# A change to a kernel

A Trainium2 kernel in raw Bass. Each change is traced through the code before it is run; then its result is given, and at the end why.

## The inputs

From the reference program:

~~~python
D_MODEL = 1024
BATCH = 1
SEQ = 256
DEPTH = 1
HEAD_DIM = 64
A_GROUPS = 4
A_WIDTH = A_GROUPS * HEAD_DIM
CHUNK = 128
B_HEADS = 6
B_WIDTH = B_HEADS * HEAD_DIM
DIL_PAIRS = ((128, 1), (512, 4), (2048, 16))
C_HEADS_PER_GROUP = 2
C_GROUPS = len(DIL_PAIRS)
C_HEADS = C_GROUPS * C_HEADS_PER_GROUP
C_WIDTH = C_HEADS * HEAD_DIM
C_DILATIONS = tuple(d for (w, d) in DIL_PAIRS for _ in range(C_HEADS_PER_GROUP))
N_OFFSETS = DIL_PAIRS[0][0] // DIL_PAIRS[0][1] + 1
MIX_WIDTH = A_WIDTH + B_WIDTH + C_WIDTH
IN_WIDTH = 2 * A_WIDTH + 3 * B_WIDTH + 3 * C_WIDTH
Q_BLOCK = 128
D_FF = 2816
CONV_WIDTH = 3
ROPE_THETA = 10000.0
EPS = 1e-6
N_MOD = 6
DEPTH_2 = 2
GRID_W = 64
N_HEADS = 16
N_KV_HEADS = 4
HEAD_DIM_2 = D_MODEL // N_HEADS
GROUP = N_HEADS // N_KV_HEADS
ATTN_QKV = N_HEADS * HEAD_DIM_2 + 2 * N_KV_HEADS * HEAD_DIM_2
GLA_HEADS = 4
GLA_DK = D_MODEL // 2 // GLA_HEADS
GLA_DV = D_MODEL // GLA_HEADS
GLA_QK = GLA_HEADS * GLA_DK
GLA_V = GLA_HEADS * GLA_DV
def setup_inputs(seed=0):
    out = dict(first_inputs(seed))
    for name, value in second_inputs(seed + 1).items():
        if name != "x":
            out[name + "_2"] = value
    return out
def setup_inputs(seed=0):
    import zlib
    import numpy as np
    out = dict(_drawn_inputs(seed))
    spreads = {}
    factors = {'g_sgu': 3.627,
     'conv_b': 2.971,
     'attn_q_norm_2': 8.0,
     'attn_k_norm_2': 6.744,
     'gla_b_gate_2': 3.091,
     'gla_out_norm_2': 3.114}
    for name, (base, spread) in spreads.items():
        noise = np.random.default_rng([zlib.crc32(name.encode()), seed]).standard_normal(out[name].shape)
        drawn = base * np.exp(spread * noise) if base else spread * noise
        out[name] = __import__('jax').numpy.asarray(drawn.astype(out[name].dtype))
    for name, factor in factors.items():
        out[name] = (out[name] * factor).astype(out[name].dtype)
    return out
~~~

## The kernel

This version passes the check below. Parts that the changes do not touch are left out, as marked.

~~~python
from contextlib import ExitStack
import numpy as np
import concourse.bass as bass
from concourse import mybir
ALU = mybir.AluOpType
ACT = mybir.ActivationFunctionType
AX = mybir.AxisListType
F32 = mybir.dt.float32
F32R = mybir.dt.float32r
P = 128
D = 1024
S = 256
KT = D // P
TT = S // P
HD = 64
# ... lines 16 to 23 left out
SP3 = 3 * P
# ... lines 25 to 55 left out
def constants():
# ... lines 57 to 66 left out
    win = []
    for dil in (1, 4, 16):
        for qb, width in ((0, P), (1, S)):
            back = (qb * P + r)[:, None] - np.arange(width)[None, :]
            ok = (back >= 0) & (back % dil == 0) & (back <= 128 * dil)
            win.append(np.where(ok, 0.0, -1e30))
    out["window"] = np.concatenate(win, 1)
# ... lines 74 to 81 left out
    out["head_mean"] = (k // HD == q // HD) / HD
    out["head_pick"] = (r[:, None] // HD == np.arange(2)[None, :]) / HD
    out["after"], out["twice"] = np.tile(k > q, (1, TT)), np.tile(1.0 + (k == q), (1, TT))
    out["scan_fwd"] = np.broadcast_to(t % P != 0, (P, S))
    out["scan_bwd"] = np.broadcast_to(t % P != P - 1, (P, S))
    inv = (f(10000.0) ** (-np.arange(0, HD, 2, dtype=f) / f(HD))).astype(f)
# ... lines 88 to 118 left out
def schedule():
    ada = [("ada", p, q) for p in range(2, 5) for q in range(4)]
    s = [("setup",), ("ada", 1, 0), ("ada", 1, 1), ("turn_x",), ("rows", 1), ("ada", 1, 2), ("ada", 1, 3),
         ("ada", 0, 0), ("root", 0), ("mod", 1), ("gains", 0), ("ada", 0, 1), ("ada", 0, 2), ("normed", 0), ("ada", 0, 3), ("mod", 0),
         ("scaled", 0)]
    extra = {0: [("angles",)], 1: [("rope", 0), ("rope", 1)], 2: [("rope", 2), ("rope", 3)], 3: [("rope", 4), ("rope", 5), ("w_sp",)],
             4: [("win_a", 0), ("win_a", 1), ("rows", 2), ("rows", 3), ("rows", 4)],
             5: [("win_a", 2)],
             6: [("win_a", 3), ("stick_a", 0), ("stick_a", 1)],
             7: [("win_a", 4), ("v_norm",), ("stick_b", 0), ("stick_b", 1), ("stick_a", 2)],
             8: [("win_a", 5), ("stick_a", 3), ("stick_b", 2)],
             9: [("win_b",), ("stick_a", 4), ("gate_mix",), ("stick_b", 3), ("stick_a", 5)],
             10: [("stick_b", 4), ("stick_b", 5), ("win_c", 0), ("win_c", 1), ("split", 1, 0), ("split", 1, 1),
                  ("stick_c", 0), ("win_c", 2), ("win_c", 3), ("win_d", 0), ("stick_c", 1), ("split", 1, 2),
                  ("win_c", 4), ("win_c", 5), ("win_d", 1), ("split", 1, 3), ("stick_c", 2), ("mod", 3),
                  ("win_d", 2), ("split", 1, 4), ("split", 1, 5), ("split", 1, 6), ("split", 1, 7)]}
    extra[5].append(("mod", 2))
    for n in range(11):
        s.append(("in", n))
        s += [ada.pop(0)] if n > 0 else []
        s += extra.get(n, [])
# ... lines 140 to 195 left out
def build(nc, a, out, known):
    marks, banks, counts, sems = {}, {}, {}, {}
    ctx = ExitStack()
    with ctx:
        def sb(name, shape, dt=F32):
            return ctx.enter_context(nc.sbuf_tensor(name, shape, dt))
# ... lines 202 to 205 left out
        def mark(name, *event, by=1):
            counts[name] = counts.get(name, 0) + by
            assert (name, *event) not in marks, (name, event)
            marks[(name, *event)] = (name, counts[name])
            return sem(name), by
# ... lines 211 to 213 left out
        def at(*event):
            name, value = (event[0], 1) if known is None else known[0][event]
            return sem(name), value
# ... lines 217 to 233 left out
        work = sb("work", [P, 8, S])
# ... lines 235 to 251 left out
        def area(first, n):
            return arena[:, first * S:(first + n) * S].rearrange("p (n s) -> p n s", s=S)
# ... lines 254 to 256 left out
        def evacuated(*job):
            name = "act_read" if known is not None and ("act_read", *job) in known[0] else "dve_read"
            return at(name, *job)
        def take(pe, *job):
            b = ring["set"][ring["n"] % len(ring["set"])]
            ring["n"] += 1
            if b in ring["last"]:
                pe.wait_ge(*evacuated(*ring["last"][b]))
            ring["last"][b] = job
            banks[job] = b
            return psum[b]
# ... lines 268 to 276 stand in the diff
        b_sp_b = arena[:, 45 * S:46 * S].rearrange("p (m s) -> p m s", m=2)
        def stick(h):
            if h < 4:
                return arena[:, 21 * S + h * SP3:21 * S + (h + 1) * SP3]
            return work[:, 6 * (h - 4):6 * (h - 4) + 2, :].rearrange("p n s -> p (n s)")[:, 0:SP3]
        def win_p(h):
            return arena[:, 36 * S + h * SP3:36 * S + (h + 1) * SP3]
        def win_pt(h):
            return arena[:, 27 * S + h * SP3:27 * S + (h + 1) * SP3]
        ff_g, ff_v, ff_s = area(0, 2), area(2, 2), area(4, 2)
        aq, ak, v2 = area(6, 8), area(14, 2), area(16, 2)
        att_p = area(22, 8).rearrange("p (b q) s -> p b q s", b=4)
        att_pt = area(30, 8).rearrange("p (b q) s -> p b q s", b=4)
        squares_g, spare, k_sq = area(22, 8), area(46, 2), area(20, 2)
        qx, q_sq, turned = area(38, 4), area(42, 2), area(44, 2)
        k_x, k_rms = area(18, 2), area(0, 2)
        gq, gk, gr, z_t = area(6, 4), area(10, 4), area(22, 8), area(30, 1)
        gv = arena[:, 14 * S:22 * S].rearrange("p (t c) -> p t c", t=TT)
        qe = area(31, 8).rearrange("p (h n) s -> p h n s", n=2)
        ke = area(39, 8).rearrange("p (h n) s -> p h n s", n=2)
        pair = area(0, 4).rearrange("p (b t) s -> p b t s", b=2)
        gla_sq, mid = work[:, 4:8, :], small[:, 0:4].rearrange("p (n t) -> p n t", n=2)
        g_last = ada[:, 1, :]
        w_gate = ada[96:128, 0, :].rearrange("p (n e) -> p n e", n=2)
        x_rows = work[:, :, :].rearrange("p n s -> p (n s)").rearrange("p (t c) -> p t c", t=TT)
# ... lines 302 to 311 left out
        block = ctx.enter_context(nc.Block())
        @block.sync
        def _(sp):
# ... lines 315 to 318 left out
            def sources(key):
# ... lines 320 to 333 left out
                if kind == "qkv":
# ... lines 335 to 338 left out
                    return [(P * j + HD * e, column_chunk(w, c0 + S * e + HD * j, HD)) for j in range(2) for e in range(2)], KT
# ... lines 340 to 347 left out
            def load_rows(j):
                at_row = 0
                for name, n in ROWS[j].items():
                    if name in ("q_norm", "k_norm"):
                        g = a[f"attn_{name}_2"]
                        for e in range(2):
                            sp.dma_start(rows[at_row:at_row + 1, j, e * HD:(e + 1) * HD], g)\
# ... lines 355 to 381 left out
            for n, key in enumerate(STREAM):
# ... lines 383 to 391 left out
                if key[0] == "wo":
                    w = a["attn_w_o_2"][0][:, key[1] * S:(key[1] + 1) * S]
                    w = w.rearrange("(t e j p) c -> t e p j c", t=2, e=2, j=4)
                    for t, e in ((0, 0), (0, 1), (1, 0), (1, 1)):
                        event = (n,) if (t, e) == (1, 1) else (n, "part", t, e)
                        sp.dma_start(wview(raw, slot, KT)[HD * e:HD * e + HD, 4 * t:4 * t + 4, :], w[t, e])\
# ... lines 398 to 401 left out
                    dst = wview(raw, slot, kt)[:, :, c0:c0 + src.shape[2]]
                    event = (n,) if j == len(parts) - 1 else (n, "part", j)
                    sp.dma_start(dst, src).then_inc(*mark(f"raw_landed{slot}", *event, by=16))
            for t in range(TT):
                for half in range(2):
                    r = slice(512 * half, 512 * half + 512)
                    sp.wait_ge(*at("y_rows", t, half))
# ... lines 409 to 418 stand in the diff
            def weights_upto(n):
                while done["hi"] <= min(n, len(SPLITS) - 1):
                    m = done["hi"]
                    r = LOAD_OF[SPLITS[m]]
                    act.wait_ge(*landed(r))
                    if m >= SPLIT_SLOTS:
                        act.wait_ge(*at("chunk_used", m - SPLIT_SLOTS))
                    act.activation(halved(w_hi, m % SPLIT_SLOTS, SPLITS[m]), halved(raw, r % RAW_SLOTS, SPLITS[m]),
                                   ACT.Copy).then_inc(*mark("w_hi", m))
# ... lines 428 to 430 left out
            def high(idx, k, src, func=ACT.Copy, **kw):
# ... lines 432 to 437 left out
            def unscaled(i):
                for k in range(KT):
                    act.wait_ge(*at("x_new", X_OF_NORM[i], k))
                    high(SET_OF_NORM[i], k, x_t[:, k, :], ACT.Identity, scale=norm_gain(i)[:, k:k + 1])
            def squares(i, n):
                for k in (2 * n, 2 * n + 1):
                    act.wait_ge(*at("x_new", X_OF_NORM.get(i, i), k))
                    if i == 3:
                        act.activation(squares_g[:, k, :], x_t[:, k, :], ACT.Square, scale=col("g_final", k))\
                            .then_inc(*mark("square", i, k))
                    else:
                        act.activation(work[:, k, :], x_t[:, k, :], ACT.Square).then_inc(*mark("square", i, k))
            def sums():
                act.wait_ge(*at("job", "sum", 2))
                act.activation(rstd[:, :], bank("sum", 2)[:, 0:S], ACT.Ln, scale=1.0 / D, bias=cst("eps"))\
                    .then_inc(*mark("log_first", 0))
                act.wait_ge(*at("log_first", 0))
                act.activation(spare[:, 0, :], rstd[:, :], ACT.Exp, scale=-1.0).then_inc(*mark("first_squared", 0))
                act.wait_ge(*at("dve_read", "sum", 2))
                act.activation(spare[:, 0, :], spare[:, 1, :], ACT.Ln, scale=1.0 / D, bias=cst("eps"))\
                    .then_inc(*mark("log_second", 0))
                act.wait_ge(*at("log_both", 0))
                act.activation(rstd_x[:, :], spare[:, 1, :], ACT.Exp, scale=-0.5).then_inc(*mark("rstd_both", 3))
                act.activation(rstd[:, :], rstd[:, :], ACT.Exp, scale=-0.5).then_inc(*mark("first_rstd", 0))
            def total(i):
                act.wait_ge(*at("job", "sum", i))
                dst = rstd
                act.activation(dst[:, :], bank("sum", i)[:, 0:S], ACT.Sqrt, scale=1.0 / D, bias=cst("eps"))\
                    .then_inc(*mark("act_read", "sum", i))
            def copy(job, dst, func=ACT.Copy, **kw):
                act.wait_ge(*at("job", *job))
                act.activation(dst, bank(*job)[:, 0:S], func, **kw).then_inc(*mark("act_read", *job))
# ... lines 470 to 476 left out
            def ada_sums(p, q):
                if q == 3:
# ... lines 479 to 481 left out
                    act.activation(ada[:, p % 2, 0:512], bank("ada", p)[:, :], ACT.Copy).then_inc(*mark("act_read", "ada", p))
            def turn_x():
                for j in range(4):
                    act.wait_ge(*at("job", "x", j))
                    act.activation(x_t[:, 2 * j:2 * j + 2, :], bank("x", j)[:, :].rearrange("p (k s) -> p k s", k=2),
                                   ACT.Copy).then_inc(*mark("act_read", "x", j))
                    for k in (2 * j, 2 * j + 1):
                        same(("x_new", 0, k), ("act_read", "x", j))
# ... lines 490 to 493 left out
            def root(i):
                if i == 0:
                    act.wait_ge(*at("x_new", 0, KT - 1))
                for k in range(KT):
                    act.wait_ge(*at("x_new", i, k))
                    act.activation(work[:, k, :], x_t[:, k, :], ACT.Square).then_inc(*mark("square", i, k))
                copy(("sum", i), rstd[:, :], ACT.Sqrt, scale=1.0 / D, bias=cst("eps"))
# ... lines 501 to 508 left out
            def take_in(n):
                ahead(("in", n))
                for m in range(2):
                    job = ("in", n, m)
                    t = 2 * n + m
                    if n < 3:
                        copy(job, cqk[:, t, :], scale=0.125 if t < 3 else 1.0)
                    elif n == IN_U:
                        act.wait_ge(*at("job", "w_sp", 0))
                        copy(job, u_t[:, m, :], ACT.Gelu_apprx_tanh)
# ... lines 519 to 530 stand in the diff
                        copy(job, vals[:, m, (n - 8) * S:(n - 7) * S])
            def v_norm():
                act.wait_ge(*at("v_sum", 0))
                act.activation(small[:, 8:16], small[:, 0:8], ACT.Sqrt, scale=1.0 / HD, bias=cst("eps"))\
                    .then_inc(*mark("v_root", 0))
            def stick_a(h):
                act.wait_ge(*at("job", "stick", h))
                if h in (0, 2):
                    act.preload_act_table_set("natural_log_exp_and_others")
                act.activation(stick(h), bank("stick", h)[:, 0:SP3], ACT.Abs).then_inc(*mark("stick_act", h, 0))
                act.wait_ge(*at("stick_act", h, 0))
                act.activation(stick(h), stick(h), ACT.Exp, scale=-1.0).then_inc(*mark("stick_act", h, 1))
                act.wait_ge(*at("stick_act", h, 1))
                act.activation(stick(h), stick(h), ACT.Ln, bias=cst("one")).then_inc(*mark("stick_act", h, 2))
            def stick_b(h):
                act.wait_ge(*at("stick_tail", h))
                act.activation(stick(h), bank("stick", h)[:, 0:SP3], ACT.Exp).then_inc(*mark("act_read", "stick", h))
            def win_a(h):
                act.wait_ge(*at("win_max", h))
                for q in range(TT):
                    pr = win_p(h)[:, 0:P] if q == 0 else win_p(h)[:, P:SP3]
                    act.activation(pr, pr, ACT.Exp, bias=small[:, 32 + 2 * h + q:33 + 2 * h + q],
                                   accum_out=small[:, 48 + 2 * h + q:49 + 2 * h + q]).then_inc(*mark("win_exp", h, q))
            def win_b():
                act.wait_ge(*at("win_rel", 0))
                act.activation(small[:, 64:76], small[:, 64:76], ACT.Exp).then_inc(*mark("win_factor", 0))
            def win_c(h):
                act.wait_ge(*at("job", "win_t", h))
                act.activation(win_pt(h), bank("win_t", h)[:, 0:SP3], ACT.Copy).then_inc(*mark("act_read", "win_t", h))
# ... lines 560 to 565 left out
            def ff_up(i):
                ahead(("gate", i))
                for f in range(2):
# ... lines 569 to 571 left out
                    act.activation(ff_g[:, f, :], bank("gate", i, f)[:, 0:S], ACT.Identity,
                                   scale=col("conv_w2", 2 * i + f), bias=col("conv_b", 2 * i + f))\
                        .then_inc(*mark("ff_newest", "gate", i, f))
                ahead(("val", i))
                for f in range(2):
# ... lines 577 to 579 left out
                    act.activation(ff_v[:, f, :], bank("val", i, f)[:, 0:S], ACT.Identity,
                                   scale=col("conv_w2", 22 + 2 * i + f), bias=col("conv_b", 22 + 2 * i + f))\
# ... lines 582 to 584 left out
                for f in range(2):
# ... lines 586 to 588 left out
                    act.activation(a_hi[:, 2 * (i % 2) + f, :], ff_v[:, f, :], ACT.Copy)\
# ... lines 590 to 595 left out
            def q_a(t):
# ... lines 597 to 601 left out
                act.activation(qx[:, t % 4, :], bank(*job)[:, 0:S], ACT.Identity, scale=small[:, 120:121])\
# ... lines 603 to 605 left out
                act.activation(q_sq[:, t % 2, :], bank(*job)[:, 0:S], ACT.Square).then_inc(*mark("act_read", *job))
# ... lines 607 to 609 left out
            def k_b(t):
                act.wait_ge(*at("job", "k_mean", t))
                act.activation(k_rms[:, t, :], bank("k_mean", t)[:, 0:S], ACT.Ln, bias=cst("eps"))\
                    .then_inc(*mark("act_read", "k_mean", t))
                act.wait_ge(*at("act_read", "k_mean", t))
                act.activation(k_rms[:, t, :], k_rms[:, t, :], ACT.Exp, scale=-0.5).then_inc(*mark("k_rstd", t))
# ... lines 616 to 619 left out
            def q_scale(c):
# ... lines 621 to 624 left out
                act.activation(f, f, ACT.Exp, scale=-0.5).then_inc(*mark("q_factor", c))
            def att_a(t):
# ... lines 627 to 629 left out
                for n in range(2):
                    for q in range(TT):
                        j = TT * n + q
                        act.activation(att_p[:, 2 * (t % 2) + n, q, :], bank("att", t, n)[:, q * S:(q + 1) * S], ACT.Exp,
                                       scale=q_mean[:, q, 2 * t + n:2 * t + n + 1], bias=pair_small(t, 1)[:, j:j + 1],
                                       accum_out=pair_small(t, 2)[:, j:j + 1])\
                            .then_inc(*(mark("act_read", "att", t, n) if q else mark("att_exp", t, n)))
            def att_b(t):
                for n in range(2):
# ... lines 639 to 641 left out
                    act.activation(att_pt[:, 2 * (t % 2) + n, :, :],
                                   bank("att_t", t, n)[:, :].rearrange("p (k s) -> p k s", k=TT), ACT.Copy)\
                        .then_inc(*mark("act_read", "att_t", t, n))
# ... lines 645 to 675 left out
            def gate(h):
# ... lines 677 to 685 left out
                act.activation(work[:, 0:2, :], work[:, 0:2, :], ACT.Exp, scale=-1.0).then_inc(*mark("gate_exp", h))
                act.wait_ge(*at("gate_exp", h))
                act.activation(work[:, 0:2, :], work[:, 0:2, :], ACT.Ln, bias=cst("one")).then_inc(*mark("gate_ln", h))
                act.wait_ge(*at("gate_sum", h, 1))
                act.activation(mid[:, :, :] if h == 0 else small[:, 4 * h:4 * h + 4].rearrange("p (n t) -> p n t", n=2),
                               work[:, 4:6, HD - 1::P], ACT.Exp, scale=1.0 / 16).then_inc(*mark("gate_mid", h))
                act.wait_ge(*at("gate_rel", h))
                act.activation(qe[:, h, :, :], work[:, 6:8, :], ACT.Exp, scale=1.0 / 16).then_inc(*mark("decay", h, 0))
                act.activation(ke[:, h, :, :], work[:, 6:8, :], ACT.Exp, scale=-1.0 / 16).then_inc(*mark("decay", h, 1))
            def mix(h):
# ... lines 696 to 698 left out
                act.activation(pair[:, h % 2, :, :], bank("pair_fwd", h)[:, :].rearrange("p (t s) -> p t s", t=TT),
                               ACT.Copy).then_inc(*mark("act_read", "pair_fwd", h))
# ... lines 701 to 707 left out
            def head_root(h):
                act.wait_ge(*at("job", "gla_sum", h))
                act.activation(work[:, h, :], bank("gla_sum", h)[:, 0:S], ACT.Sqrt, scale=1.0 / S, bias=cst("eps"))\
                    .then_inc(*mark("act_read", "gla_sum", h))
            def finish():
                for half in range(2):
                    for t in range(TT):
                        act.wait_ge(*at("job", "turned", t, half))
                        act.activation(work[:, 4 * t + 2 * half:4 * t + 2 * half + 2, :],
                                       bank("turned", t, half)[:, :].rearrange("p (n s) -> p n s", n=2), ACT.Square,
                                       accum_out=small[:, 64 + 2 * half + t:65 + 2 * half + t])\
                            .then_inc(*mark("last_square", t, half))
# ... lines 720 to 734 left out
        def _(dve):
# ... lines 736 to 776 left out
            def sums():
# ... lines 778 to 781 left out
                dve.tensor_tensor(spare[:, 1, :], spare[:, 0, :], rstd[:, :], ALU.add).then_inc(*mark("log_both", 0))
            def total(i):
                dve.wait_ge(*at("act_read", "sum", i))
# ... lines 785 to 802 left out
            def angles():
# ... lines 804 to 813 left out
                dve.tensor_scalar(angle[:, 5, :], angle[:, 5, :], -MAGIC, None, ALU.add).then_inc(*mark("reduce", 3))
                for j, part in enumerate(TWO_PI):
                    dve.wait_ge(*at("reduce", 3 + j))
                    dve.scalar_tensor_tensor(out=angle[:, 4, :], in0=angle[:, 5, :], scalar=-part,
                                             in1=angle[:, 4, :], op0=ALU.mult, op1=ALU.add)\
# ... lines 819 to 825 left out
                dve.tensor_scalar(angle[:, 3, :], angle[:, 3, :], -1.0, float(np.pi / 2), ALU.mult, ALU.add)\
# ... lines 827 to 833 left out
            def modulation(p):
                dve.wait_ge(*at("job", "mod", p))
                dve.wait_ge(*at("cols", 1))
                dve.tensor_tensor(mod[:, KT * p:KT * p + KT].rearrange("p (h b) -> p b h", h=2),
                                  bank("mod", p)[:, 0:KT].rearrange("p (b h) -> p b h", h=2),
                                  col("b_ada", KT * p, KT).rearrange("p (h b) -> p b h", h=2),
                                  ALU.add).then_inc(*mark("dve_read", "mod", p))
            def gains(n):
                if n == 0:
                    dve.wait_ge(*at("dve_read", "mod", 1))
                    dve.scalar_tensor_tensor(out=gain[:, 0, :], in0=mod[:, 8:16], scalar=1.0, in1=col("g_mix", 0, KT),
                                             op0=ALU.add, op1=ALU.mult).then_inc(*mark("gains", 0))
                elif n == 1:
                    dve.wait_ge(*at("dve_read", "mod", 2))
                    dve.tensor_scalar(gain[:, 2, :], mod[:, 16:24], 1.0, None, ALU.add).then_inc(*mark("gains", 1))
                elif n == 2:
                    dve.wait_ge(*at("dve_read", "mod", 4))
                    dve.scalar_tensor_tensor(out=gain[:, 1, :], in0=mod[:, 32:40], scalar=1.0,
                                             in1=col("g_ffn", 0, KT), op0=ALU.add, op1=ALU.mult)\
                        .then_inc(*mark("gains", 2))
                else:
                    dve.wait_ge(*at("dve_read", "mod", 5))
                    dve.tensor_scalar(gain[:, 3, :], mod[:, 40:48], 1.0, None, ALU.add).then_inc(*mark("gains", 3))
                    dve.wait_ge(*at("gains", 3))
            def root(i):
                dve.wait_ge(*at("act_read", "sum", i))
# ... lines 860 to 869 left out
            def scaled(i):
# ... lines 871 to 873 left out
                for k in range(KT + 1):
                    if k < KT and i > 0:
                        normed(i, k)
                    if k > 0:
                        m = 24 * i + k - 1
                        dve.wait_ge(*at("high", SET_OF_NORM[i], k - 1))
                        dve.scalar_tensor_tensor(out=h_lo[:, k - 1, :], in0=y_t[:, k - 1, :], scalar=mod[:, m:m + 1],
                                                 in1=h_hi[:, k - 1, :].bitcast(F32), op0=ALU.add, op1=ALU.subtract)\
                            .then_inc(*mark("low", SET_OF_NORM[i], k - 1))
            def rope(t):
                dve.wait_ge(*at("job", "rope", t))
                dve.wait_ge(*at("sine", 1))
                if t == 0:
                    dve.wait_ge(*at("square", 0, KT - 1))
                    dve.wait_ge(*at("job", "sum", 0))
                else:
                    dve.wait_ge(*at("roped", t - 1, 2))
                dve.tensor_tensor(work[:, 0, :], cqk[:, t, :], angle[:, 1, :], ALU.mult).then_inc(*mark("roped", t, 0))
# ... lines 892 to 906 stand in the diff
                dve.tensor_tensor(sq, v_tok, v_tok, ALU.mult).then_inc(*mark("v_square", 0))
                dve.wait_ge(*at("v_square", 0))
                dve.tensor_reduce(small[:, 0:8], sq.rearrange("p t (g c) -> p (t g) c", c=HD), AX.X, ALU.add)\
                    .then_inc(*mark("v_sum", 0))
                dve.wait_ge(*at("v_root", 0))
                dve.reciprocal(small[:, 8:16], small[:, 8:16]).then_inc(*mark("v_rstd", 0))
                dve.wait_ge(*at("v_rstd", 0))
                dve.tensor_tensor(v_nrm.rearrange("p t (g c) -> p (t g) c", c=HD),
                                  v_tok.rearrange("p t (g c) -> p (t g) c", c=HD),
                                  small[:, 8:16].rearrange("p (n o) -> p n o", o=1).broadcast_to([P, 8, HD]), ALU.mult)\
                    .then_inc(*mark("v_normed", 0))
            def gate_mix():
                dve.wait_ge(*at("b_sp_landed", 3))
                for m in range(2):
                    dve.wait_ge(*at("job", "gated", m))
                    if m == 0:
                        dve.wait_ge(*at("low", 0, KT - 1))
                        dve.wait_ge(*at("act_read", "in", IN_U, 1))
                    dve.scalar_tensor_tensor(out=blocks3(work[:, 4 + m, :]), in0=blocks3(bank("gated", m)[:, 0:S]),
                                             scalar=col("g_sgu", m),
                                             in1=b_sp_b[:, m:m + 1, :].broadcast_to([P, TT, P]),
                                             op0=ALU.mult, op1=ALU.add).then_inc(*mark("dve_read", "gated", m))
                    dve.wait_ge(*at("dve_read", "gated", m))
                    dve.tensor_tensor(y_t[:, m, :], work[:, 4 + m, :], u_t[:, m, :], ALU.mult)\
# ... lines 931 to 935 left out
            def stick_a(h):
                dve.wait_ge(*at("stick_act", h, 2))
                dve.scalar_tensor_tensor(out=stick(h), in0=bank("stick", h)[:, 0:SP3], scalar=0.0, in1=stick(h),
                                         op0=ALU.max, op1=ALU.add).then_inc(*mark("stick_soft", h))
                dve.wait_ge(*at("stick_soft", h))
                dve.tensor_tensor(diag(stick(h)), diag(stick(h)), before(), ALU.mult).then_inc(*mark("stick_masked", h))
            def stick_b(h):
                dve.wait_ge(*at("act_read", "stick", h))
                dve.scalar_tensor_tensor(out=diag(stick(h)), in0=diag(stick(h)), scalar=1.0, in1=before(),
                                         op0=ALU.min, op1=ALU.mult).then_inc(*mark("stick_weight", h))
            def stick_c(m):
                dve.wait_ge(*at("job", "stick_o", m))
                dve.tensor_copy(y_t[:, 2 + m, :], bank("stick_o", m)[:, 0:S]).then_inc(*mark("dve_read", "stick_o", m))
                same(("full", 1, 2 + m), ("dve_read", "stick_o", m))
            def win_a(h):
                dve.wait_ge(*at("job", "win", h))
                o = CONST_AT["window"][0] + (h // 2) * SP3
                dve.tensor_tensor(win_p(h), bank("win", h)[:, 0:SP3], const[:, o:o + SP3], ALU.add)\
                    .then_inc(*mark("dve_read", "win", h))
                dve.wait_ge(*at("dve_read", "win", h))
                dve.tensor_reduce(small[:, 16 + 2 * h:17 + 2 * h], win_p(h)[:, 0:P], AX.X, ALU.max)\
                    .then_inc(*mark("win_red", h, 0))
                dve.tensor_reduce(small[:, 17 + 2 * h:18 + 2 * h], win_p(h)[:, P:SP3], AX.X, ALU.max)\
# ... lines 959 to 962 left out
            def win_b():
# ... lines 964 to 975 left out
                dve.tensor_reduce(tot, tmp.rearrange("p (g x) -> p x g", g=3), AX.X, ALU.add)\
# ... lines 977 to 987 left out
            def win_d(m):
                dve.wait_ge(*at("job", "win_o", m))
                dve.tensor_copy(y_t[:, 5 + m, :], bank("win_o", m)[:, 0:S]).then_inc(*mark("dve_read", "win_o", m))
# ... lines 991 to 1077 left out
            def turn(dst, src, job, event):
# ... lines 1079 to 1085 left out
                dve.tensor_tensor(dst, turned[:, 0, :], turned[:, 1, :], ALU.add).then_inc(*mark(*event))
            def q_b(t):
                dve.wait_ge(*at("job", "axial", t))
                dve.wait_ge(*at("r_eps", 1))
                for j in range(TT):
                    dve.tensor_scalar(q_mean[:, j, 2 * t:2 * t + 2], bank("axial", t)[:, S + 2 * j:S + 2 * j + 2],
                                      r_eps[:, TT + j:TT + j + 1], None, ALU.add).then_inc(*mark("q_mean", t, j))
# ... lines 1093 to 1106 left out
            def att_a(t):
                if t >= 2:
                    dve.wait_ge(*at("act_read", "att", t - 2, 1))
# ... lines 1110 to 1120 left out
            def att_scale(t):
                dve.wait_ge(*at("act_read", "att", t, 1))
# ... lines 1123 to 1156 left out
            def gate(h):
# ... lines 1158 to 1171 left out
                dve.tensor_tensor_scan(work[:, 5, ::-1], cst("scan_bwd")[:, ::-1], work[:, 3, ::-1], 0.0,
                                       ALU.mult, ALU.add).then_inc(*mark("gate_sum", h, 1))
# ... lines 1174 to 1200 left out
            def mix(h):
                dst = pair[:, h % 2, :, :].rearrange("p t s -> p (t s)").rearrange("p (n c) -> p n c", c=P)[:, 0:4:3, :]
                dve.wait_ge(*at("act_read", "pair_fwd", h))
# ... lines 1204 to 1213 left out
            def head_norm(h):
                dve.wait_ge(*at("act_read", "gla_sum", h))
                dve.reciprocal(work[:, h, :], work[:, h, :]).then_inc(*mark("gla_rstd", h))
# ... lines 1217 to 1225 left out
            def finish():
# ... lines 1227 to 1234 left out
                for t in range(TT):
                    for half in range(2):
                        r = slice(512 * half, 512 * half + 512)
                        dve.scalar_tensor_tensor(out=y_rows[:, t, r], in0=bank("turned", t, half)[:, :],
                                                 scalar=small[:, 72 + t:73 + t], in1=g_last[:, r],
                                                 op0=ALU.mult, op1=ALU.mult).then_inc(*mark("y_rows", t, half))
# ... lines 1241 to 1253 left out
        def _(pe):
# ... lines 1255 to 1314 left out
            def turn_rows(j):
# ... lines 1316 to 1318 left out
                pe.transpose(take(pe, "rows", j)[:, 0:n], rows[0:n, j, :], cst("ident")[0:n, 0:n])\
# ... lines 1320 to 1323 left out
            def turn_x():
                pe.wait_ge(*at("x_landed", 0))
                for j in range(4):
                    dst = take(pe, "x", j)
# ... lines 1328 to 1333 left out
            def turn_w_sp():
                pe.wait_ge(*at("w_sp_landed", 0))
                dst = take(pe, "w_sp", 0)
# ... lines 1337 to 1339 left out
            def ada_step(p, q):
# ... lines 1341 to 1350 left out
                for kk in range(2):
                    for half in range(2):
                        g = 32 * (2 * kk + half)
                        ins = pe.matmul(dst[g:g + 32, :], c_rep[:, 2 * q + kk, :], src[:, kk, 512 * half:512 * half + 512],
                                        start=(q == 0), stop=(q == 3), skip_group_check=True)
                ins.then_inc(*mark("ada_added", p, q))
            def modulation(p):
                pe.wait_ge(*at("act_read", "ada", p))
                dst = take(pe, "mod", p)
# ... lines 1360 to 1363 left out
            def root(i):
                dst = take(pe, "sum", i)[:, 0:S]
                for k in range(KT):
                    pe.wait_ge(*at("square", i, k))
                    ins = pe.matmul(dst, cst("ones"), work[:, k, :], start=(k == 0), stop=(k == KT - 1))
# ... lines 1369 to 1371 left out
            def rope(t):
                pe.wait_ge(*at("act_read", "in", t // 2, t % 2))
                pe.matmul(take(pe, "rope", t)[:, 0:S], cst("rope_swap"), cqk[:, t, :], start=True, stop=True)\
                    .then_inc(*mark("job", "rope", t))
            def gate_mix():
                pe.wait_ge(*at("v_normed", 0))
                pe.wait_ge(*at("dve_read", "w_sp", 0))
                for m in range(2):
                    dst = take(pe, "gated", m)
                    for g in range(2):
                        for t in range(TT):
                            f = (2 * m + g) * HD
                            ins = pe.matmul(dst[64 * g:64 * g + 64, t * P:t * P + P], v_nrm[:, t, f:f + HD],
# ... lines 1385 to 1396 stand in the diff
                pe.matmul(dst[:, 0:S], cst("tail"), s[:, 0:S], start=False, stop=False, skip_group_check=True)
# ... lines 1398 to 1424 stand in the diff
                for n in range(3):
                    ins = pe.transpose(dst[:, n * P:(n + 1) * P], win_p(h)[:, n * P:(n + 1) * P], cst("ident"))
# ... lines 1427 to 1436 stand in the diff
                if i == 0:
                    ring["set"] = range(4)
                project_chunk(2, ("gate", i))
                project_chunk(2, ("val", i))
            def mlp_up(layer, i):
                if i == 0:
                    ring["set"] = range(4)
# ... lines 1444 to 1489 left out
            def sums():
                dst = take(pe, "sum", 2)
                for i, src in ((2, work), (3, squares_g)):
                    pe.wait_ge(*at("tree", i, 2))
                    ins = pe.matmul(dst[:, (i - 2) * S:(i - 1) * S], cst("ones"), src[:, 0, :], start=True, stop=True,
                                    skip_group_check=True)
                ins.then_inc(*mark("job", "sum", 2))
            def total(i):
                pe.wait_ge(*at("tree", i, 2))
                pe.matmul(take(pe, "sum", i)[:, 0:S], cst("ones"), work[:, 0, :], start=True, stop=True)\
                    .then_inc(*mark("job", "sum", i))
            def r_cols(i):
                pe.wait_ge(*(at("rstd_both", 3) if i == 3 else at("rstd", i)))
                dst, src = take(pe, "r_cols", i), (rstd_x if i == 3 else rstd)
# ... lines 1504 to 1507 left out
            def q_b(t):
                dst = take(pe, "axial", t)
                pe.wait_ge(*at("act_read", "qkv", 2 + t // 2, t % 2))
                pe.matmul(dst[:, 0:S], cst("axial_swap"), qx[:, t % 4, :], start=True, stop=True,
                          skip_group_check=True)
# ... lines 1513 to 1524 left out
            def att_a(t):
# ... lines 1526 to 1528 left out
                for n in range(2):
                    half = slice(HD * n, HD * n + HD)
# ... lines 1531 to 1543 left out
            def att_o(t):
                pe.wait_ge(*at("act_read", "att_t", t, 1))
                pe.wait_ge(*at("act_read", "qkv", V_CHUNK, 1))
                dst = take(pe, "att_o", t)
                for n in range(2):
                    g = 2 * (t // 4) + n
                    for k in range(TT):
                        ins = pe.matmul(dst[HD * n:HD * n + HD, 0:S], v2[:, k, g * HD:g * HD + HD],
                                        att_pt[:, 2 * (t % 2) + n, k, :], start=(k == 0), stop=(k == TT - 1),
                                        skip_group_check=True)
# ... lines 1554 to 1580 left out
            def mixed(h):
                pe.wait_ge(*at("paired", h))
                pe.wait_ge(*at("act_read", "gla", 8, 1))
# ... lines 1584 to 1595 left out
            def finish():
                for half in range(2):
                    for t in range(TT):
# ... lines 1599 to 1603 left out
                        ins.then_inc(*mark("job", "turned", t, half))
# ... lines 1605 to 1627 left out
    for _ in range(2):
# ... lines 1629 to 1635 left out
~~~

## The check

Each version is built for the chip and then run in the instruction-level simulator with its race detector on. The run must end, and the outputs must be finite and agree with the reference within bounds. A version can fail by a data race, a semaphore race, a deadlock, NaN or inf, wrong values, a read of memory that it has not written, or a refusal by the build. The simulator fills memory that was never written with NaN and refuses most reads of bytes that still belong to an earlier tile.

## Change 1, to the kernel above

~~~diff
--- before.py
+++ after.py
@@ -268,9 +268,9 @@
         def bank(*job):
             return psum[0 if known is None else known[1][job]]
         u_t, v_tok, v_nrm = area(0, 2), area(2, 2), area(4, 2)
-        bqz, bk_t = area(6, 6), area(12, 3)
+        bq_t, bk_t = area(6, 3), area(12, 3)
         vals = arena[:, 15 * S:21 * S].rearrange("p (t c) -> p t c", t=TT)
-        cqk, cqz, ck_t = area(21, 6), area(27, 6), area(33, 3)
+        cqk, cq_t, ck_t = area(21, 6), area(27, 3), area(33, 3)
         w_sp_r = arena[:, 0:2 * S].rearrange("p (g s) -> p g s", g=4)
         w_sp_t = arena[:, 46 * S:48 * S].rearrange("p (g s) -> p g s", g=4)
         angle = area(38, 6)
@@ -409,10 +409,6 @@
                     sp.dma_start(out[0, t * P:(t + 1) * P, r], y_rows[:, t, r])\
                         .then_inc(*mark("out_landed", t, half, by=16))
             sp.wait_ge(*at("out_landed", TT - 1, 1))
-        @block.gpsimd
-        def _(pool):
-            pool.memset(bqz, 0.0).then_inc(*mark("zeroed", 0))
-            pool.memset(cqz, 0.0).then_inc(*mark("zeroed", 1))
         @block.scalar
         def _(act):
             done = {"hi": 0}
@@ -519,12 +515,7 @@
                     elif n == IN_V:
                         copy(job, v_tok[:, m, :], ACT.Gelu_apprx_tanh)
                     elif n < 6 and t - 6 < 3:
-                        act.wait_ge(*at("job", *job))
-                        act.wait_ge(*at("zeroed", 0))
-                        act.activation(bqz[0:64, 2 * (t - 6), :], bank(*job)[0:64, 0:S], ACT.Copy, scale=0.125)\
-                            .then_inc(*mark("b_q", t - 6))
-                        act.activation(bqz[64:128, 2 * (t - 6) + 1, :], bank(*job)[64:128, 0:S], ACT.Copy,
-                                       scale=0.125).then_inc(*mark("act_read", *job))
+                        copy(job, bq_t[:, t - 6, :], scale=0.125)
                     elif n < 6:
                         copy(job, bk_t[:, t - 9, :])
                     else:
@@ -892,15 +883,8 @@
                 dve.tensor_tensor(work[:, 1, :], bank("rope", t)[:, 0:S], angle[:, 0, :], ALU.mult)\
                     .then_inc(*mark("dve_read", "rope", t))
                 dve.wait_ge(*at("dve_read", "rope", t))
-                if t < 3:
-                    dve.wait_ge(*at("zeroed", 1))
-                    dve.tensor_tensor(cqz[0:64, 2 * t, :], work[0:64, 0, :], work[0:64, 1, :], ALU.add)\
-                        .then_inc(*mark("roped", t, 1))
-                    dve.tensor_tensor(cqz[64:128, 2 * t + 1, :], work[64:128, 0, :], work[64:128, 1, :], ALU.add)\
-                        .then_inc(*mark("roped", t, 2))
-                else:
-                    dve.tensor_tensor(ck_t[:, t - 3, :], work[:, 0, :], work[:, 1, :], ALU.add)\
-                        .then_inc(*mark("roped", t, 2))
+                dst = cq_t[:, t, :] if t < 3 else ck_t[:, t - 3, :]
+                dve.tensor_tensor(dst, work[:, 0, :], work[:, 1, :], ALU.add).then_inc(*mark("roped", t, 2))
             def v_norm():
                 dve.wait_ge(*at("act_read", "in", IN_V, 1))
                 sq = work[:, 2:4, :]
@@ -1385,12 +1369,18 @@
                                             w_sp_t[:, 2 * m + g, :], start=True, stop=True, skip_group_check=True)
                     ins.then_inc(*mark("job", "gated", m))
             def stick_a(h):
+                if h % 2:
+                    return
                 pe.wait_ge(*at("act_read", "in", 5, 1))
-                dst = take(pe, "stick", h)
-                k = bk_t[:, h // 2, :]
-                pe.matmul(dst[:, 0:S], k[:, 0:P], bqz[:, h, :], start=True, stop=False, skip_group_check=True)
-                pe.matmul(dst[:, S:SP3], k[:, P:S], bqz[:, h, P:S], start=False, stop=False, skip_group_check=True)\
-                    .then_inc(*mark("job", "stick", h))
+                dst = [take(pe, "stick", h + e) for e in range(2)]
+                k, q = bk_t[:, h // 2, :], bq_t[:, h // 2, :]
+                for e in range(2):
+                    half = slice(HD * e, HD * e + HD)
+                    pe.matmul(dst[e][:, 0:S], k[half, 0:P], q[half, :], start=True, stop=False, skip_group_check=True)
+                for e in range(2):
+                    half = slice(HD * e, HD * e + HD)
+                    pe.matmul(dst[e][:, S:SP3], k[half, P:S], q[half, P:S], start=False, stop=False, skip_group_check=True)\
+                        .then_inc(*mark("job", "stick", h + e))
             def stick_b(h):
                 pe.wait_ge(*at("stick_masked", h))
                 s, dst = stick(h), bank("stick", h)
@@ -1398,27 +1388,33 @@
                 pe.matmul(dst[:, P:S], cst("tail_all"), s[:, S:SP3], start=False, stop=False, skip_group_check=True)
                 pe.matmul(dst[:, S:SP3], cst("tail"), s[:, S:SP3], start=False, stop=True, skip_group_check=True)\
                     .then_inc(*mark("stick_tail", h))
-            def values_out(dst, h, column, prob):
-                o = 64 * (h % 2)
-                pe.matmul(dst[o:o + 64, 0:S], vals[:, 0, column:column + HD], prob[:, 0:S], start=True, stop=False,
-                          skip_group_check=True)
-                return pe.matmul(dst[o:o + 64, P:S], vals[:, 1, column:column + HD], prob[:, S:SP3], start=False,
-                                 stop=True, skip_group_check=True)
+            def values_out(dst, m, column, probs):
+                for t in range(TT):
+                    for e in range(2):
+                        c = column + (2 * m + e) * HD
+                        prob = probs[e][:, 0:S] if t == 0 else probs[e][:, S:SP3]
+                        ins = pe.matmul(dst[HD * e:HD * e + HD, t * P:S], vals[:, t, c:c + HD], prob, start=(t == 0),
+                                        stop=(t == 1), skip_group_check=True)
+                return ins
             def stick_c(m):
                 dst = take(pe, "stick_o", m)
-                for h in (2 * m, 2 * m + 1):
-                    pe.wait_ge(*at("stick_weight", h))
-                    pe.wait_ge(*at("act_read", "in", 10, 1))
-                    ins = values_out(dst, h, h * HD, stick(h))
-                ins.then_inc(*mark("job", "stick_o", m))
+                pe.wait_ge(*at("stick_weight", 2 * m + 1))
+                pe.wait_ge(*at("act_read", "in", 10, 1))
+                values_out(dst, m, 0, (stick(2 * m), stick(2 * m + 1))).then_inc(*mark("job", "stick_o", m))
             def win_a(h):
+                if h % 2:
+                    return
                 if h == 0:
                     pe.wait_ge(*at("roped", 5, 2))
-                dst = take(pe, "win", h)
-                pe.matmul(dst[:, 0:P], cqz[:, h, 0:P], ck_t[:, h // 2, 0:P], start=True, stop=True,
-                          skip_group_check=True)
-                pe.matmul(dst[:, P:SP3], cqz[:, h, P:S], ck_t[:, h // 2, :], start=True, stop=True,
-                          skip_group_check=True).then_inc(*mark("job", "win", h))
+                dst = [take(pe, "win", h + e) for e in range(2)]
+                k, q = ck_t[:, h // 2, :], cq_t[:, h // 2, :]
+                for e in range(2):
+                    half = slice(HD * e, HD * e + HD)
+                    pe.matmul(dst[e][:, P:SP3], q[half, P:S], k[half, :], start=True, stop=True, skip_group_check=True)
+                for e in range(2):
+                    half = slice(HD * e, HD * e + HD)
+                    pe.matmul(dst[e][:, 0:P], q[half, 0:P], k[half, 0:P], start=True, stop=True, skip_group_check=True)\
+                        .then_inc(*mark("job", "win", h + e))
             def win_c(h):
                 pe.wait_ge(*at("win_scaled", h, 1))
                 dst = take(pe, "win_t", h)
@@ -1427,10 +1423,8 @@
                 ins.then_inc(*mark("job", "win_t", h))
             def win_d(m):
                 dst = take(pe, "win_o", m)
-                for h in (2 * m, 2 * m + 1):
-                    pe.wait_ge(*at("act_read", "win_t", h))
-                    ins = values_out(dst, h, 6 * HD + h * HD, win_pt(h))
-                ins.then_inc(*mark("job", "win_o", m))
+                pe.wait_ge(*at("act_read", "win_t", 2 * m + 1))
+                values_out(dst, m, 6 * HD, (win_pt(2 * m), win_pt(2 * m + 1))).then_inc(*mark("job", "win_o", m))
             def project(kind, n):
                 project_chunk(USES[kind], (kind, n))
             def ff_up(i):
~~~

### Trace

1. The diff, hunk by hunk.
   - Areas: `bqz` (arena 6-11) becomes `bq_t` (6-8). `cqz` (27-32) becomes `cq_t` (27-29). `bk_t` and `ck_t` stay.
   - GpSimd block: both memsets and the `zeroed` semaphore go.
   - ACT `take_in`: two half-partition writes become one `copy` into `bq_t`. Mark `b_q` goes.
   - DVE `rope`: one 128-partition add into `cq_t` or `ck_t`. `roped t,1` goes.
   - PE `stick_a` and `win_a`: even h takes two banks and computes both heads with K=64 halves. Odd h returns.
   - PE `values_out`, `stick_c`, `win_d`: loop order is t then e, with one wait per pair.

2. Do the smaller areas hold what is read? For n=3..5, t runs 6..11. t-6 = 0,1,2 fills `bq_t` slots 0-2 over all 128 partitions, and t-9 = 0..2 fills `bk_t`. Head h reads slot h//2, partitions 64*(h%2) onward, so h=5 reads slot 2, partitions 64-127. `rope` t=0..2 fills `cq_t` and t=3..5 fills `ck_t`. Every byte of both operands has a writer, and no zero padding is read.

3. Do the waits that went with the removed blocks leave a gap? The printed waits on `zeroed` stood only beside the removed writes, and they go too. `pe.wait_ge(*at("act_read", "in", 5, 1))` covers the `bq_t` copies, which are earlier on ACT's FIFO queue. `roped 5,2` covers the earlier ropes, each of which waited for `roped t-1,2`. The marks are recomputed by `mark`. No printed wait names `b_q` or `roped t,1`.

4. Are the K=64 operands legal, and can two row tiles collide? For e=1, both `k[half, ...]` and `q[half, ...]` start at partition 64, an allowed start. The e=0 and e=1 products go to `dst[0]` and `dst[1]`, which are two consecutive ring banks. The Trainium skill's PSUM page warns about different row tiles writing one bank, and here each bank sees only one row half during the pair. This closes on `dst = [take(pe, "stick", h + e) for e in range(2)]`.

5. Do the accumulation bits hold? In `stick_a`, [0:S] with start=True clears the bank. [S:SP3] with start=False then finds clear bits and overwrites. In `win_a`, the second start=True clears bits only, so columns P:SP3 keep their data, and nothing accumulates afterwards. In `values_out`, e=0 writes partitions 0-63 and e=1 writes 64-127. The PSUM page makes the zero region bank × written quadrants, so the second start does not disturb the first. At t=1, columns P:S carry set bits and add. Columns 0:P hold only the t=0 term. This matches the old arithmetic.

6. Do the merged waits cover both heads? `stick_weight 2m+1` is a later count on the same DVE-fed semaphore as 2m, and `act_read win_t 2m+1` likewise on ACT. `win_d` also reads `vals`, and PE's `stick_c(0)` has already waited for `act_read in 10,1` earlier in the list. `win_pt` overlays arena 27-35, and its first write follows `job win_t 0`, issued after all the `win_a` products. These close.

7. Does moving the odd heads' takes forward hurt the bank ring? `take` does this: `if b in ring["last"]: pe.wait_ge(*evacuated(*ring["last"][b]))`. For a stick job that event is `act_read stick h`, incremented by ACT `stick_b(h)` after `stick_tail h`, which PE itself produces in `stick_b(h)`. A take that wraps onto bank `stick h` before PE issues `stick_b(h)` would therefore block PE on its own later work.

8. How large can the ring be? Each bank is read 512 fp32 wide, i.e. 2 KiB, and PSUM has 8 such banks, so the ring has at most 8 entries. The initial set is in left-out lines. An ada bank taken at n=5 and held to n=8 would see more than 7 takes in the passing code, so ada presumably sits outside the ring, making it smaller still. The bound of 8 is enough here.

9. Stick 0 and 1 by hand. They are taken at n=6, after which come in7 (2) and win4, win5 (2), then `stick_b` 0 and 1. Stick 0's bank sees stick1 plus four, i.e. 5 takes. No wrap with 8, 7 or 6.

10. Stick 2 and 3. Both are now taken at n=7 by `stick_a(2)`. Stick 2 sees stick3, in8 (2), with win_a(5) and stick_a(3) returning at once: 3 takes, then `stick_b 2`. This is fine.
    Stick 3 waits for `("stick_b", 3)` in list 9: `[("win_b",), ("stick_a", 4), ("gate_mix",), ("stick_b", 3), ("stick_a", 5)]`.
    Takes after stick 3: in8 m0 (1), in8 m1 (2), in9 m0 (3), in9 m1 (4), stick4 (5), stick5 (6), gated0 (7), gated1 (8).
    With a ring of 8, the eighth take, `take(pe, "gated", 1)`, lands on stick 3's bank. With 7 it is gated0, with 6 stick5. An ada take in the ring would only bring it sooner.

11. Can `act_read stick 3` arrive at that take? ACT `stick_b(3)` waits for `stick_tail 3`, marked by the last matmul of PE `stick_b(3)`. PE reaches that only after `gate_mix`, and PE is blocked inside `gate_mix` or before it. The cycle closes: PE waits for ACT, and ACT waits for PE.

12. Was this safe before? Stick 3 was taken at n=8, followed by in9 (2), stick4 and gated (2): 5 takes, or 6 with ada. No wrap with 7 or 8. Stick5 was taken only after `stick_b 3`. So the early takes of stick 3 and stick 5 are what close the loop.

13. What rests on unseen lines? PE's dispatch and `project_chunk` are left out. The printed reads use a separate bank key for `("in", n, m)`, m=0,1, and `take` registers one job each, so two takes per chunk follow. A PE order different from `schedule()` is not shown.

14. Other places. For stick 4, stick5, gated (2) and in10 (2) give 5 takes before `stick_b 4`, so it is safe at 8. Win 3 and win 5 are evacuated by DVE `win_a`, which needs no later PE work behind a blocked take.

15. Weighing. The data, bits, row tiles and merged waits hold. The bank ring does not: stick 3's bank is wanted again before PE issues the tail products that let it be evacuated, for every ring size up to 8. The cycle is met on every schedule, before any output is written. The forecast is a deadlock on PE around `gate_mix` of list 9.

Verdict before the run: it deadlocks (chance of passing: 12 in 100).

### Result

The version deadlocked.

~~~text
DeadlockException: Deadlock detected!
simulate(): machine quiescent with 44 timeline(s) still parked — deadlock:
  core 0 I-12537: parked on SemWait { wait: SyncWait { sync_type: semaphore, id: 96, ant_name: Some("barrier_Pool_Activation_PE_DVE_SP_gather"), wait_mode: sem_ge_imm, wait_value: Some(4), wait_reg: None }, receive_overhead_ns: 8 }
  core 0 I-139: parked on SemWait { wait: SyncWait { sync_type: semaphore, id: 107, ant_name: Some("ada_added"), wait_mode: sem_ge_imm, wait_value: Some(18), wait_reg: None }, receive_overhead_ns: 0 }
  core 0 I-2253: parked on SemWait { wait: SyncWait { sync_type: semaphore, id: 121, ant_name: Some("job"), wait_mode: sem_ge_imm, wait_value: Some(53), wait_reg: None }, receive_overhead_ns: 11 }
  core 0 I-5019: parked on SemWait { wait: SyncWait { sync_type: semaphore, id: 122, ant_name: Some("act_read"), wait_mode: sem_ge_imm, wait_value: Some(33), wait_reg: None }, receive_overhead_ns: 29 }
[cut]
~~~

## Trying a fix

Steps 10 and 11 found it. Counted from printed marks, I-5019's wait for `act_read` 33 is stick 3's evacuation; I-2253's `job` 53 is likely a `gated` product. The message is cut. PE must issue `stick_b(3)` before those takes, so list 9 needs reordering.

~~~diff
--- before.py
+++ after.py
@@ -128,5 +128,5 @@
              7: [("win_a", 4), ("v_norm",), ("stick_b", 0), ("stick_b", 1), ("stick_a", 2)],
              8: [("win_a", 5), ("stick_a", 3), ("stick_b", 2)],
-             9: [("win_b",), ("stick_a", 4), ("gate_mix",), ("stick_b", 3), ("stick_a", 5)],
+             9: [("win_b",), ("stick_b", 3), ("stick_a", 4), ("gate_mix",), ("stick_a", 5)],
              10: [("stick_b", 4), ("stick_b", 5), ("win_c", 0), ("win_c", 1), ("split", 1, 0), ("split", 1, 1),
                   ("stick_c", 0), ("win_c", 2), ("win_c", 3), ("win_d", 0), ("stick_c", 1), ("split", 1, 2),
~~~

Stick 3 now sees four takes, in8 and in9, before its tail products; stick 4 sees five before `stick_b(4)`. Both fit a ring of six or more, which the passing kernel already needed. ACT and DVE likely follow the same list, and their `stick_b(3)` needs no later PE work. The main risk is a hidden overlap in `work`, since job stick 5 now precedes `gate_mix`, or a race in left-out lines. Chance of passing: 85 in 100.

The patched version passed the check.

The pass bears out that issuing `stick_b(3)` before the stick 4 and `gated` takes cures the cycle; the patched version was not run on a chip. The ring size and the reading of `job` 53 stay guesses about left-out lines. The forecast's "job stick 5 now precedes `gate_mix`" was already so in the failing version. The merged heads all stay; list 9's stick 4 and gate products now queue behind stick 3's tail.

## Why change 1 failed

The rule comes from the code: `take` may ask for a bank again only after PE has issued whatever its evacuation depends on. A stick bank therefore has to see fewer takes before its `stick_b` than the ring has banks.

Before the change that held because an odd head was taken in its own later list entry, stick 3 in list 8.

The semaphore waits form a true cycle, so a chip would hang too; not run.

The trace in hindsight. The cause was reached properly: steps 7, 10 and 11 decided it. Recounted, the takes after stick 3 are 2, 2, 2 and 2, and before the change 2, 1 and 2, as steps 10 and 12 say. The ring size left open in step 8 is not printed: by the marks, seven banks fit if setup has a rows job and `job` 53 is gated 0, eight if it has none and 53 is gated 1. Step 8's count for ada speaks for seven, since a bank kept outside the ring leaves seven of PSUM's eight. That count and step 13 rested on left-out dispatch lines; both fit the message. No second fault showed, and the patched version keeps the merged waits and half-partition products that steps 2 to 6 closed.

To carry over. When a change moves or adds takes from a bank ring, count every take between a job's take and the PE step that its evacuation depends on; the count must stay below the ring size.
